# A change to a kernel

A Trainium2 kernel in Tile. Each change is traced through the code before it is run; then its result is given, and at the end why.

## The inputs

From the reference program:

~~~python
D_MODEL = 1024
BATCH = 1
SEQ = 512
DEPTH = 2
N_MIXERS = 2
POOL_WINDOWS = (2, 4, 8, 16)
N_POOL_GROUPS = len(POOL_WINDOWS)
POOL_GROUP_DIM = D_MODEL // N_POOL_GROUPS
HEAD_DIM = 64
N_HEADS = D_MODEL // HEAD_DIM
DIL_CONFIGS = ((128, 1), (512, 4), (2048, 16))
N_DIL_GROUPS = len(DIL_CONFIGS)
ATTN_WIDTH = N_HEADS * HEAD_DIM
QKV_WIDTH = N_DIL_GROUPS * 3 * ATTN_WIDTH
D_FF = 2816
MACARON_WEIGHT = 0.5
ALPHA = (2.0 * DEPTH) ** 0.25
BETA = (8.0 * DEPTH) ** -0.25
LN_EPS = 1e-5
MASK_VALUE = -1e30
RET_HEADS = 4
RET_DK = 64
RET_DV = 128
RET_CHUNK = 128
RET_THETA = 10000.0
DSA_HEADS = 8
DSA_KV_HEADS = 2
DSA_DH = 64
DSA_ROT = DSA_DH // 4
ROPE_THETA = 500000.0
IDX_HEADS = 4
IDX_DH = 64
IDX_ROT = IDX_DH // 4
TOPK_MAX = 256
Q_BLOCK = 128
GLA_HEADS = 4
GLA_DK = 64
GLA_DV = 128
GLA_RANK = 16
GLA_TAU = 16.0
GLA_CHUNK = 64
N_BRANCH = 3
RMS_EPS = 1e-6
RET_W = RET_HEADS * RET_DV
DSA_W = DSA_HEADS * DSA_DH
GLA_W = GLA_HEADS * GLA_DV
_drawn_inputs = setup_inputs
def setup_inputs(seed=0):
    out = dict(first_inputs(seed))
    for name, value in second_inputs(seed + 1).items():
        if name != "x":
            out[name + "_2"] = value
    return out
def setup_inputs(seed=0):
    import zlib
    import numpy as np
    out = dict(_drawn_inputs(seed))
    spreads = {}
    factors = {'pre_norm_2': 5.792,
     'post_norm_2': 8.0,
     'gla_w_lr_2': 8.0,
     'gla_b_lr_2': 49.888,
     'w_br_dsa_2': 4.236}
    for name, (base, spread) in spreads.items():
        noise = np.random.default_rng([zlib.crc32(name.encode()), seed]).standard_normal(out[name].shape)
        drawn = base * np.exp(spread * noise) if base else spread * noise
        out[name] = jnp.asarray(drawn.astype(out[name].dtype))
    for name, factor in factors.items():
        out[name] = (out[name] * factor).astype(out[name].dtype)
    return out
~~~

## The kernel

This version passes the check below. Parts that the changes do not touch are left out, as marked.

~~~python
import math
import numpy as np
import concourse.bass as bass
import concourse.tile as tile
from concourse import mybir
F32 = mybir.dt.float32
F32R = mybir.dt.float32r
I32 = mybir.dt.int32
AF = mybir.ActivationFunctionType
ALU = mybir.AluOpType
PSUM = bass.MemoryType.PSUM
P = 128
S = 512
D = 1024
NT = S // P
KT = D // P
D_FF = 2816
DEPTH = 2
ALPHA = (2.0 * DEPTH) ** 0.25
LN_EPS = 1e-5
RMS_EPS = 1e-6
# ... lines 22 to 45 stand in the diff
                K.nc.sync.dma_start(t[:, :, b:b + x.shape[2]], x)
# ... lines 47 to 69 stand in the diff
        r = self.ready.pop(self.nuse)
        self.nuse += 1
        return r
class K:
    raw_bufs = 2
    split_bufs = 5
    split_ahead = 4
    def __init__(self, tc, ctx):
        self.tc = tc
        self.nc = tc.nc
# ... lines 80 to 85 stand in the diff
        self.pend = []
        self.bgs = []
        self.recent = None
    def bank(self):
# ... lines 90 to 96 stand in the diff
        for f in p:
            f()
    def bg(self, gen, rate):
        self.bgs.append([gen, rate, 0.0])
    def tick(self, w=1.0):
        for e in list(self.bgs):
            e[2] += e[1] * w
            while e[2] >= 1.0:
                e[2] -= 1.0
                try:
                    next(e[0])
                except StopIteration:
                    self.bgs.remove(e)
                    break
# ... lines 111 to 116 left out
    nc.tensor.matmul(ps, s[0], m[0], start=start, stop=False)
    nc.tensor.matmul(ps, s[0], m[1], start=False, stop=False)
    nc.tensor.matmul(ps, s[1], m[0], start=False, stop=stop)
def f1_chunks(w, cols, pair=2):
    k = w.shape[0] // P
    res = []
    i = 0
    while i < len(cols):
        n = 1
        while n < pair and i + n < len(cols) and cols[i + n] == cols[i] + n * P:
            n += 1
        src = w[:, cols[i]:cols[i] + n * P].rearrange("(a p) b -> p a b", p=P)
        res.append((src, [(0, k, j * P, (j + 1) * P) for j in range(n)]))
        i += n
    return res
def f2_chunks(w, k0, k1, c0, c1, kn=4, part=2):
    res = []
    k = k0
    while k < k1:
        n = min(kn, k1 - k)
        src = w[k * P:(k + n) * P, c0:c1].rearrange("(a p) b -> p a b", p=P)
        res.append((src, [(j, min(j + part, n), 0, c1 - c0) for j in range(0, n, part)]))
        k += n
    return res
def all_toks(v):
    return v
def f1_tile(k, act, ps, w, kts, toks=all_toks):
    h, lo = w
    for j, kt in enumerate(kts):
        mm3(k.nc, toks(ps), (h[:, j, :], lo[:, j, :]),
            (toks(act[0][:, kt, :]), toks(act[1][:, kt, :])),
            start=(j == 0), stop=(j == len(kts) - 1))
        k.tick()
def f2(k, st, act_of, kts, ncols, evac, tail=0, after=None):
    nc = k.nc
    n = len(kts)
    ps = [k.bank() for _ in range(NT)]
    i = 0
    body = n - tail
    while i < body:
        h, lo = st.next()
        a = h.shape[1]
        for j in range(a):
            for t in range(NT):
                ah, al = act_of(kts[i + j])
                sl = slice(t * P, (t + 1) * P)
                mm3(nc, ps[t][:, :ncols], (ah[:, sl], al[:, sl]), (h[:, j, :], lo[:, j, :]),
                    start=(i + j == 0), stop=(i + j == n - 1))
                k.tick()
        i += a
    assert i == body
    res = []
    while i < n:
        h, lo = st.next(len(res))
        res.append((i, h, lo))
        i += h.shape[1]
    for t in range(NT):
        for i0, h, lo in res:
            for j in range(h.shape[1]):
                ah, al = act_of(kts[i0 + j])
                sl = slice(t * P, (t + 1) * P)
                mm3(nc, ps[t][:, :ncols], (ah[:, sl], al[:, sl]), (h[:, j, :], lo[:, j, :]),
                    start=(i0 + j == 0), stop=(i0 + j == n - 1))
        k.flush(1)
        evac(t, ps[t])
def f2_tok(k, st, act, nparts, ncols, evac, first=False):
    ws = [st.next(i) for i in range(nparts)]
    held = []
    if first:
        held, k.pend = k.pend, []
# ... lines 187 to 189 left out
        ps = k.bank()
        sl = slice(t * P, (t + 1) * P)
        kt = 0
        for h, lo in ws:
# ... lines 194 to 200 left out
def transpose_x(k, t, src, perm=False):
    nc = k.nc
    for q in range(2):
        ps = k.bank()
# ... lines 205 to 207 left out
        pv = ps.rearrange("p (a b) -> p a b", a=4)
        hi = k.xTh[:, 4 * q:4 * q + 4, t * P:(t + 1) * P]
        lo = k.xTl[:, 4 * q:4 * q + 4, t * P:(t + 1) * P]
# ... lines 211 to 226 left out
    st = pool.tile([P, 2, 6], F32, name="st", tag="st")
# ... lines 228 to 233 left out
    nc.vector.scalar_tensor_tensor(x, x, r, B, op0=ALU.mult, op1=ALU.add)
# ... lines 235 to 237 left out
def load_gb(k, pool, a, i, j, tags=("G", "B")):
    G = pool.tile([P, D], F32, name="G", tag=tags[0])
    B = pool.tile([P, D], F32, name="B", tag=tags[1])
    k.nc.sync.dma_start(G, a["ln_gain"][i, j:j + 1, :].to_broadcast([P, D]))
    k.nc.sync.dma_start(B, a["ln_bias"][i, j:j + 1, :].to_broadcast([P, D]))
    return G, B
# ... lines 244 to 247 left out
def f1_first(k, st, n, perm=False):
    ws = [st.next(i) for i in range(n)]
    pss = [k.bank() for _ in range(n)]
    for i in range(n):
        if i == n - 1:
            k.flush()
        f1_tile(k, (k.xTh, k.xTl), pss[i], ws[i], range(KT), half_toks(0, perm))
# ... lines 255 to 315 stand in the diff
PAD = 8
def pool_plan(a):
    res = []
    for g in POOL_ORDER:
        res += f1_chunks(a["pool_w_in"][0], [2 * g * P, (2 * g + 1) * P])
    wg = a["pool_w_group"][0].rearrange("g (a p) b -> p (g a) b", p=P)
    res.append((wg, [(2 * g, 2 * g + 2, 0, 256) for g in POOL_ORDER]))
    for c in range(2):
        for k0 in (4, 0):
            res += f2_chunks(a["pool_w_out"][0], k0, k0 + 4, c * 512, (c + 1) * 512)
    return res
def pool_mixer(k, st, a, lnj):
    nc, tc = k.nc, k.tc
    with tc.tile_pool(name="pm", bufs=1, reuse_waits="tile") as pl, \
            tc.tile_pool(name="pmt", bufs=2, reuse_waits="tile") as tp:
        G, B = load_gb(k, pl, a, 0, lnj)
# ... lines 332 to 336 left out
        W = S + 2 * PAD
# ... lines 338 to 341 left out
        def mix(g, f, u):
            hw = POOL_WINDOWS[g] // 2
            s, lo, hi = u, 0, W
            d = 0
            for lev in range(g + 1):
                n = tp.tile([P, W], F32, name="s", tag="s", bufs=3)
                if lev == 0:
                    a0, a1 = 1, 0
                else:
                    a0 = a1 = 1 << (lev - 1)
                lo, hi = lo + a0, hi - a1
# ... lines 353 to 363 left out
        first = f1_first(k, st, 4)
# ... lines 365 to 390 left out
        cs = slice(c * 512, (c + 1) * 512)
# ... lines 392 to 399 left out
HD = 64
# ... lines 401 to 406 left out
    res = np.full((NT, P, 512), MASKED, np.float64)
# ... lines 408 to 423 left out
    res = []
# ... lines 425 to 428 left out
    res = []
    for g in (1, 2):
        c = dil_cols(g, 2, j * 256)
        src = w[:, c:c + 256].rearrange("(a p) b -> p a b", p=P)
        res.append((src, [(0, 4, 0, 256), (4, 8, 0, 256)]))
    return res
DIL_ORDER = (("qk", 0), ("v", 0), ("qk", 1), ("qk", 2), ("v", 1), ("qk", 3), ("qk", 4), ("v", 2),
# ... lines 436 to 438 left out
    res = []
# ... lines 440 to 444 left out
def dilated_mixer(k, st, a, lnj):
    nc, tc = k.nc, k.tc
    slopes = alibi_slopes()
    with tc.tile_pool(name="dmo", bufs=1, reuse_waits="tile") as po:
        oT = [po.tile([P, S], F32, name=f"oT{i}") for i in range(KT)]
        with tc.tile_pool(name="dm", bufs=1, reuse_waits="tile") as pl, \
                tc.tile_pool(name="dmq", bufs=2, reuse_waits="tile") as pq, \
                tc.tile_pool(name="dmt", bufs=2, reuse_waits="tile") as tp:
# ... lines 453 to 499 left out
            def make_qk(hp):
                first = f1_first(k, st, 4, True) if hp == 0 else {}
                res = {}
                for j, (g, which) in enumerate(DIL_TILES):
# ... lines 504 to 508 left out
                    nm = f"{'qkv'[which]}{g}"
# ... lines 510 to 512 left out
                    pv = ps.rearrange("p (r l) -> p r l", r=4)
# ... lines 514 to 521 left out
                    else:
                        t = pq.tile([P, 2, S], F32, name=nm, tag=nm)
                        for hh in range(2):
                            rows, other = slice(hh * HD, (hh + 1) * HD), slice((1 - hh) * HD, (2 - hh) * HD)
# ... lines 526 to 531 left out
                for c0, c1 in ((0, 4), (4, 5)):
                    ps = k.bank()
                    for c in range(c0, c1):
                        nc.tensor.transpose(ps[:, (c - c0) * P:(c - c0 + 1) * P], vt[:, c * P:(c + 1) * P], k.ident)
                    nc.scalar.activation(v[:, c0:c1, :, :HD],
                                         ps[:, :(c1 - c0) * P].rearrange("p (c h e) -> p c h e", h=2, e=HD), AF.Copy)
                qk[hp] = ([res[f"q{g}"] for g in range(N_DIL)], [res[f"k{g}"] for g in range(N_DIL)], v)
            def attend(hp):
                q, kk, v0 = qk.pop(hp)
                units = [(i, hh) for i in range(NT) for hh in range(2)]
                sc, pr, pt, on = {}, {}, {}, {}
                def products(i):
# ... lines 544 to 551 stand in the diff
                            nc.tensor.matmul(ps[g - 1][r * 32:(r + 1) * 32, 256:],
                                             q[g][:, r * P + i * 32:r * P + (i + 1) * 32],
                                             kk[g][:, :, r * P:(r + 1) * P],
                                             start=True, stop=True, tile_position=(0, r * 32))
                    return ps
                def scores(u):
                    i, hh = units[u]
                    if hh == 0:
                        sc[i] = products(i)
                    ps = sc[i]
                    s = tp.tile([P, 512], F32, name="sc", tag="sc")
                    far = slice(256 + hh * P, 256 + (hh + 1) * P)
                    for g, (c0, c1, x) in enumerate(((0, 256, ps[hh][:, :256]), (256, 384, ps[0][:, far]),
# ... lines 565 to 579 left out
                def weigh(u):
                    i, hh = units[u]
# ... lines 582 to 627 left out
            with tc.tile_pool(name="dmlt", bufs=2, reuse_waits="tile") as pz:
                G, B = load_gb(k, pq, a, 1, lnj, ("k1", "k2"))
                def split(kt):
                    nc.scalar.activation(k.xTh[:, kt, :], oT[kt], AF.Copy)
                    nc.vector.tensor_tensor(k.xTl[:, kt, :], oT[kt], f32(k.xTh[:, kt, :]), ALU.subtract)
# ... lines 633 to 650 left out
ROT = ((10000.0, 32), (500000.0, 8))
BR_RET, BR_DSA, BR_GLA = 0, 1, 2
def merge_plan(a, l, b, w):
    res = []
# ... lines 655 to 665 left out
    res = tok(IN["ret_v"])
    for k0 in (0, 4):
        rows = slice(k0 * P, (k0 + 4) * P)
        src = [w[rows, c:c + n].rearrange("(a p) b -> p a b", p=P)
               for c, n in ((IN["idx_q"], IDX_N), (IN["gla_a"], 16))]
# ... lines 671 to 691 left out
    for n, B in enumerate(GLA_NEAR):
# ... lines 693 to 699 left out
def rope_tables(k, a):
# ... lines 701 to 704 left out
    with tc.tile_pool(name="rope", bufs=1, reuse_waits="tile") as pl:
# ... lines 706 to 737 left out
def rope(k, T, t, src, dst, H, which):
    nc = k.nc
    half = ROT[which][1]
    off = 0 if which == 0 else 32
    s = src.rearrange("p (h e) -> p h e", e=64)
    d = dst.rearrange("p (h e) -> p h e", e=64)
    n4 = 4 * H * half
    tmp = T.s2("rp")[:, :n4] if n4 <= S else T.s4("rp").rearrange("p a b -> p (a b)")[:, :n4]
    tmp = tmp.rearrange("p (a b) -> p a b", a=4)
    c, n = [x[:, t:t + 1, off:off + half].to_broadcast([P, H, half]) for x in (k.cos, k.sin)]
    x1, x2 = s[:, :, :half], s[:, :, half:2 * half]
    m = [tmp[:, i, :].rearrange("p (h e) -> p h e", e=half) for i in range(4)]
    for o, x, y in ((m[0], x1, c), (m[1], x2, n), (m[2], x2, c), (m[3], x1, n)):
# ... lines 751 to 797 stand in the diff
    ss = pool.tile([P, 2], F32, name="ss", tag="ss")
    sq = pool.tile([P, 512], F32, name="sqx", tag="sqx")
    for c in range(2):
        nc.scalar.activation(sq, x[:, c * 512:(c + 1) * 512], AF.Square, accum_out=ss[:, c:c + 1])
    nc.vector.tensor_tensor(z, x, mod[1], ALU.mult)
    ve = pool.tile([P, 1], F32, name="ve", tag="ve")
    nc.vector.tensor_tensor(ve, ss[:, 0:1], ss[:, 1:2], ALU.add)
    nc.vector.tensor_scalar(ve, ve, 1.0 / D, RMS_EPS, op0=ALU.mult, op1=ALU.add)
    r = pool.tile([P, 1], F32, name="rstd", tag="rstd")
    nc.gpsimd.tensor_tensor(r, ve, k.mhalf[:, :1], ALU.pow)
    nc.vector.scalar_tensor_tensor(z, z, r, mod[0], op0=ALU.mult, op1=ALU.add)
    return lambda: transpose_x(k, t, z)
def branch_T(k, on, n, bh, bl):
    nc = k.nc
    ps = k.bank()
    for j in range(4):
        nc.tensor.transpose(ps[:, j * P:(j + 1) * P], on[:, j * P:(j + 1) * P], k.ident)
    pv = ps.rearrange("p (a b) -> p a b", a=4)
    h, lo = bh[:, :, n * P:(n + 1) * P], bl[:, :, n * P:(n + 1) * P]
    nc.scalar.activation(h, pv, AF.Copy)
    nc.vector.tensor_tensor(lo, pv, f32(h), ALU.subtract)
def head_norm_gate(k, T, po, gate, n, bh, bl):
# ... lines 820 to 834 left out
    for h in range(RH):
        cs = slice(h * P, (h + 1) * P)
# ... lines 837 to 841 left out
class Slots:
    def __init__(self, k, n8, n4, n2, ctx):
        mk = lambda nm, b: ctx.enter_context(k.tc.tile_pool(name=nm, bufs=b, reuse_waits="tile"))
        self.p8, self.p4, self.p2, self.p = mk("s8", n8), mk("s4", n4), mk("s2", n2), mk("sm", 4)
    def s8(self, name, dt=F32):
        return self.p8.tile([P, 4, S], dt, name=name, tag="s8")
    def s4(self, name, dt=F32):
        return self.p4.tile([P, 2, S], dt, name=name, tag="s4")
    def s2(self, name, dt=F32):
        return self.p2.tile([P, S], dt, name=name, tag="s2")
    def small(self, n, name):
        return self.p.tile([P, n], F32, name=name, tag=name)
    def tile(self, shape, dt, name, tag, bufs=2):
        return self.p.tile(shape, dt, name=name, tag=tag, bufs=bufs)
def stacked(k, T, o, heads, flip, alloc):
    nc = k.nc
    o2 = alloc("st").rearrange("p (h s e) -> p h s e", s=2, e=64)
    ov = o.rearrange("p (h e) -> p h e", e=64)
    res = alloc("sT").rearrange("p (h e) -> p h e", e=P)
    for h0, h1, hi in ((0, flip, 0), (flip, heads, 1)):
        if h1 > h0:
            nc.scalar.activation(o2[:, h0:h1, hi, :], ov[:, h0:h1, :], AF.Copy)
            nc.vector.tensor_tensor(o2[:, h0:h1, 1 - hi, :], ov[:, h0:h1, :], f32(o2[:, h0:h1, hi, :]), ALU.subtract)
    yield
    yield
    for c in range(0, heads, 4):
        ps = k.bank().bitcast(F32R)
        for h in range(4):
            nc.tensor.transpose(ps[:, h * P:(h + 1) * P], o2[:, c + h, :, :].rearrange("p s e -> p (s e)"), k.ident_r)
        nc.scalar.activation(res[:, c:c + 4, :], ps.rearrange("p (h e) -> p h e", e=P), AF.Copy)
        yield
    return res
# ... lines 874 to 898 stand in the diff
    def tile(self, shape, dt, name, tag):
        return self.T.s2(name, dt) if shape[1] == S else self.T.small(shape[1], "n" + name)
def select(k, T, iq, ik, iw, eq):
    nc = k.nc
    for i in range(1, NT):
        n = (i + 1) * P
        q = yield from stacked(k, T, iq[:, i, :], 4, 4, lambda nm: T.s2(nm, F32R))
        sc = T.s2("isc")
        for h in range(4):
            ps = k.bank()
            stacked_scores(k, ps, q[:, h, :], ik, 0, n)
# ... lines 910 to 921 left out
        for _ in range(TOPK // 8):
# ... lines 923 to 929 left out
def key_values(k, T, kt, v, before, fade=None):
    nc = k.nc
    ps = k.bank()
# ... lines 933 to 937 left out
    st = T.s2("kv").rearrange("p (h s e) -> p h s e", h=2, s=2)
    pv = ps[:, :2 * P].rearrange("p (h e) -> p h e", h=2)
    for p in range(2):
        rows, other = slice(p * 64, p * 64 + 64), slice(64 - p * 64, 128 - p * 64)
# ... lines 942 to 966 left out
        ts = slice(n * P, (n + 1) * P)
        ps = [k.bank(), k.bank()]
# ... lines 969 to 981 left out
    fin = iter(())
# ... lines 983 to 998 left out
    for _ in fin:
        yield
def wait(n):
    for _ in range(n):
# ... lines 1003 to 1007 left out
        ps = k.bank()
# ... lines 1009 to 1016 left out
    bc = T.s4("bc")
# ... lines 1018 to 1020 left out
def gla(k, T, aT, wlr, bcol, qk, v, gate_of, bh, bl):
    nc = k.nc
    bc = yield from gla_scan(k, T, aT, wlr, bcol)
# ... lines 1024 to 1031 left out
    V = nc.vector
# ... lines 1033 to 1053 left out
        kk, q = [qk[:, i:i + 2, :].rearrange("p i (n e) -> p (i n) e", e=2 * B) for i in (2, 0)]
# ... lines 1055 to 1062 left out
        cs, ts = slice(c0, c0 + 6), slice(c0 * 64, c0 * 64 + 384)
# ... lines 1064 to 1077 left out
    W = []
# ... lines 1079 to 1083 left out
        rows = slice(p * 64, p * 64 + 64)
# ... lines 1085 to 1087 left out
    for li in range(len(GLA_NEAR)):
        nxt, queries = level(GLA_NEAR[li + 1] if li + 1 < len(GLA_NEAR) else 32)
        if li == 1:
            yield from wait(5)
        ps = k.bank()
# ... lines 1093 to 1107 left out
    for segs, B in (([(0, 32, 32), (64, 96, 32)], 64), ([(0, 64, 64)], 0)):
# ... lines 1109 to 1111 left out
        per = 512 // (4 * m)
        ps = [k.bank() for _ in range(NT // per)]
# ... lines 1114 to 1126 left out
    kt, st = [], [None]
    for n in range(NT - 1):
        ps = k.bank()
# ... lines 1130 to 1138 left out
    gate = gate_of()
    while gate is None:
        yield
        gate = gate_of()
# ... lines 1143 to 1147 left out
def sparse_attention(k, T, dq, ks, v, gate, eq, bh, bl):
    nc = k.nc
    units = [(i, h) for i in range(NT) for h in range(8)]
    pr, pt, ov, q = {}, {}, {}, {}
# ... lines 1152 to 1156 left out
        ps = k.bank()
# ... lines 1158 to 1170 left out
        ps = k.bank()
# ... lines 1172 to 1194 left out
        ts = slice(i * P, (i + 1) * P)
# ... lines 1196 to 1200 left out
    ahead = iter(())
    for s in range(len(units) + 5):
        if s % 8 == 3 and s // 8 + 1 < NT:
            ahead = turn_q(s // 8 + 1)
# ... lines 1205 to 1209 left out
def merge(k, st, T, bh, bl, y, first):
    nc = k.nc
    for fp in range(4):
# ... lines 1213 to 1219 left out
        h, lo = st.next()
        for j in range(2):
            f = 2 * fp + j
            ps = k.bank()
            cs = slice(j * P, (j + 1) * P)
            f1_tile(k, (bh, bl), ps, (h[:, :, cs], lo[:, :, cs]), range(4))
            yf = y[f // 4][:, f % 4, :]
            if first:
                nc.vector.scalar_tensor_tensor(yf, th[j], 1.0, ps, op0=ALU.add, op1=ALU.mult)
            else:
                nc.vector.scalar_tensor_tensor(th[j], th[j], 1.0, ps, op0=ALU.add, op1=ALU.mult)
                nc.vector.tensor_tensor(yf, yf, th[j], ALU.add)
def b2_layer(k, st, a, l, T, P4, GP, xd, out):
    nc, tc = k.nc, k.tc
    V = nc.vector
    xT = (k.xTh, k.xTl)
    def keep(dst, func=AF.Copy):
        return lambda t, ps: nc.scalar.activation(dst[:, t, :], ps, func)
# ... lines 1238 to 1244 stand in the diff
        o = T.s2("io")
        nc.scalar.activation(o[:, :320], ps[:, :320], AF.Copy)
        V.tensor_scalar(iw[:, t, :], ps[:, 320:324], 0.5 * 0.125, None, op0=ALU.mult)
        V.tensor_copy(o[:, 384:400], ps[:, 324:340])
        rope(k, T, t, o[:, :320], o[:, :320], 5, 1)
        if t:
            nc.gpsimd.tensor_copy(iq[:, t, :], o[:, :256])
        def later():
            b = k.bank()
            nc.tensor.transpose(b[:16, :P], o[:, 384:400], k.ident)
            V.tensor_copy(aT[:16, t * P:(t + 1) * P], b[:16, :P])
        two_sided(k, o[:, 256:320], ik, t, 1, lambda n: T.s2("ik2", F32R)[:, :n], k.pend.append)
# ... lines 1257 to 1260 left out
    def turn_in(o, dst, t, n=4):
        def later():
            b = k.bank()
            for j in range(n):
                nc.tensor.transpose(b[:, j * P:(j + 1) * P], o[:, j * P:(j + 1) * P], k.ident)
            nc.scalar.activation(dst[:, :n, t * P:(t + 1) * P], b[:, :n * P].rearrange("p (a b) -> p a b", a=n), AF.Copy)
        k.pend.append(later)
    def evac_rqk(t, ps):
# ... lines 1269 to 1271 left out
        ov = o.rearrange("p (h e) -> p h e", e=64)
# ... lines 1273 to 1282 left out
        ps = k.bank()
# ... lines 1284 to 1292 left out
    box = {}
    k.bg(gla(k, T, aT[:16, :], wlr, k.cols["gla_b_lr_2"][:, 2 * l:2 * l + 2], gqk, gv, lambda: box.get("g"), gh, gl), 0.22)
    gla_bg = k.bgs[-1]
    merge(k, st, T, rh, rl, y, True)
    gg = T.s8("gg")
    f2_tok(k, st, xT, 4, 512, keep(gg, AF.Silu))
# ... lines 1299 to 1305 stand in the diff
        rope(k, T, t, dq[:, t, :], dq[:, t, :], 8, 1)
    f2_tok(k, st, xT, 4, 512, evac_dq)
    def evac_dkv(t, ps):
        o = T.s2("ko")[:, :P]
        nc.scalar.activation(o, ps[:, :P], AF.Copy)
        nc.scalar.activation(dv[:, t, :, :], ps[:, P:256].rearrange("p (g e) -> p g e", g=2), AF.Copy)
        rope(k, T, t, o, o, 2, 1)
        two_sided(k, o, dk, t, 2, lambda n: T.s2("dk2", F32R)[:, :n], k.pend.append)
# ... lines 1314 to 1317 left out
        ps = k.bank()
# ... lines 1319 to 1332 left out
    for kt in range(KT):
# ... lines 1334 to 1344 left out
        nc.scalar.activation(sq, ps, AF.Square, accum_out=ss[t][:, c:c + 1])
# ... lines 1346 to 1351 left out
    def evac1(t, ps):
# ... lines 1353 to 1359 left out
        for c, src in enumerate((yo[t], y1)):
            cs = slice(c * 512, (c + 1) * 512)
# ... lines 1362 to 1369 left out
    f2(k, st, act, list(range(KT)), 512, evac1, tail=KT)
    return nextmod
class Rest:
    pass
def program(tc, a, out):
    from contextlib import ExitStack
    with ExitStack() as ctx:
        k = K(tc, ctx)
        nc = k.nc
        plan = []
        for i in range(DEPTH):
            for n in ("ffn1", None, "ffn2"):
# ... lines 1382 to 1388 stand in the diff
        bridge = ctx.enter_context(tc.tile_pool(name="bridge", bufs=1, side="right", reuse_waits="tile"))
        k.bridge = bridge.tile([P, D], F32, name="bridge")
        xctx = ExitStack()
        xp = xctx.enter_context(tc.tile_pool(name="x", bufs=1, side="right", reuse_waits="tile"))
        k.x = [xp.tile([P, D], F32, name=f"x{t}") for t in range(NT)]
        k.ident = k.const.tile([P, P], F32, name="ident")
        nc.scalar.dma_start(k.ident, a["c_ident"])
        for t in range(NT):
            if t == 2:
                st.load(1)
            nc.sync.dma_start(k.x[t], a["x"][0, t * P:(t + 1) * P, :])
        k.ident_r = k.const.tile([P, P], F32R, name="ident_r")
# ... lines 1401 to 1403 left out
        k.xTh = k.const.tile([P, KT, S], F32R, name="xTh")
        k.xTl = k.const.tile([P, KT, S], F32R, name="xTl")
        dram = ctx.enter_context(tc.tile_pool(name="dram", bufs=1, space=bass.MemoryType.DRAM))
        xd = [[dram.tile([P, D], F32, name=f"xd{l}_{t}") for t in range(NT)] for l in range(DEPTH)]
        md = [dram.tile([1, 3 * D], F32, name=f"md{l}") for l in range(DEPTH)]
# ... lines 1409 to 1411 left out
        mctx = ExitStack()
        def early():
            for _ in range(4):
                yield
            load_cols(k, a)
            k.ones = k.const.tile([P, P], F32R, name="ones_r")
            nc.scalar.activation(k.ones, k.ident, AF.Copy, scale=0.0, bias=1.0)
# ... lines 1419 to 1432 stand in the diff
            for i in range(3):
                nc.gpsimd.dma_start(k.mod[i], md[0][:, i * D:(i + 1) * D].to_broadcast([P, D]))
        def to_b2(pool, t):
            nc.sync.dma_start(xd[0][t], k.x[t])
            z = k.bridge if t == NT - 1 else pool.tile([P, D], F32, name="z", tag="z")
            return modulated_norm(k, z, pool, t, k.mod, k.x[t])
        k.bg(early(), 0.09)
        for i in range(DEPTH):
            dilated = i % 2 == 1
            last = i == DEPTH - 1
            ffn(k, st, a, "ffn1", i, 0, to_xT(k, dilated))
# ... lines 1444 to 1453 left out
        R = Rest()
        bp = ctx.enter_context(tc.tile_pool(name="b2", bufs=1, reuse_waits="tile"))
# ... lines 1456 to 1463 left out
        R.late8 = bp.tile([P, P], U8, name="late8")
        k.reset = bp.tile([P, S], U8, name="reset")
        with tc.tile_pool(name="b2t", bufs=1, reuse_waits="tile") as tp:
# ... lines 1467 to 1473 left out
        R.eq = bp.tile([P, 1152], U8, name="eq")
        R.iw = bp.tile([P, NT, 4], F32, name="iw")
        R.dv = bp.tile([P, NT, 2, 64], F32, name="dv")
        R.xd, R.md = xd, md
        GP = bp.tile([P, D], F32, name="GP")
# ... lines 1479 to 1481 left out
        T = Slots(k, *SLOTS, ctx)
        for l in range(DEPTH):
            mod = b2_layer(k, st, a, l, T, R, GP, xd[l], out if l == DEPTH - 1 else None)
            if mod is not None:
                GP = mod[2]
# ... lines 1487 to 1490 left out
    rows = k.const.tile([P, P], F32, name="rows")
    cols = k.const.tile([P, 24], F32, name="cols")
    n = 0
    k.cols = {}
# ... lines 1495 to 1498 left out
        k.cols[name] = cols[:, n:n + m]
        n += m
    ps = k.bank()
# ... lines 1502 to 1533 left out
~~~

## The check

Each version is built for the chip and then run in the instruction-level simulator with its race detector on. The run must end, and the outputs must be finite and agree with the reference within bounds. A version can fail by a data race, a semaphore race, a deadlock, NaN or inf, wrong values, a read of memory that it has not written, or a refusal by the build. The simulator fills memory that was never written with NaN and refuses most reads of bytes that still belong to an earlier tile. Tile gives a tile its slot at its first write; tiles of one tag take their slots in the order in which the code first writes them, while other ready work may be reordered; a deadlock over slots is found when the kernel is built.

## Change 1, to the kernel above

~~~diff
--- before.py
+++ after.py
@@ -22,24 +22,60 @@
 def f32(ap):
     return ap.bitcast(F32)
 POOL_EVERY = 5
+class Units:
+    def __init__(self, units):
+        self.units = units
+    def order(self):
+        res = []
+        for u in range(len(self.units)):
+            res.append((u, "b11"))
+            if u:
+                res.append((u - 1, "t4"))
+            res.append((u, "b21"))
+            if u:
+                res.append((u - 1, "b22"))
+            res += [(u, n) for n in ("t2", "t1", "t3")]
+        return res + [(len(self.units) - 1, n) for n in ("b22", "t4")]
 class Stream:
-    def __init__(self, K, chunks, ahead):
+    def __init__(self, K, plan, ahead):
         self.K = K
-        self.chunks = chunks
-        self.parts = [(ci, p) for ci, (_, ps) in enumerate(chunks) for p in ps]
+        self.chunks = []
+        self.parts = []
+        for c in plan:
+            n = len(self.chunks)
+            if isinstance(c, Units):
+                for first, second in c.units:
+                    self.chunks += [(first, 0), (second, 1)]
+                for u, what in c.order():
+                    own = (n + 2 * u, n + 2 * u + 1)
+                    self.parts.append((own, what, {"t4": own[:1], "b22": own[1:]}.get(what, ())))
+                continue
+            src, ps = c
+            self.chunks.append((src, 0))
+            self.parts += [((n,), p, (n,) if i == len(ps) - 1 else ()) for i, p in enumerate(ps)]
+        self.place = []
+        count = [0, 0]
+        for _, q in self.chunks:
+            self.place.append(count[q])
+            count[q] += 1
+        self.gone = [set(), set()]
+        self.left = [0, 0]
         self.raw = {}
+        self.sums = {}
         self.ready = {}
         self.nload = 0
         self.nsplit = 0
         self.nuse = 0
         self.ahead = ahead
-    def load(self, upto):
+    def load(self, upto=None):
         K = self.K
-        while self.nload < min(upto, len(self.chunks)):
-            src, _ = self.chunks[self.nload]
+        while self.nload < len(self.chunks) and (upto is None or self.nload < upto):
+            src, q = self.chunks[self.nload]
+            if q and K.wraw2 is None or self.place[self.nload] >= self.left[q] + K.raw_bufs:
+                return
             srcs = src if isinstance(src, list) else [src]
             a, b = srcs[0].shape[1], sum(x.shape[2] for x in srcs)
-            t = K.wraw.tile([P, a * b], F32, name="wraw", tag="wraw")
+            t = (K.wraw2 if q else K.wraw).tile([P, a * b], F32, name="wraw", tag="wraw")
             t = t.rearrange("p (a b) -> p a b", a=a)
             b = 0
             for x in srcs:
@@ -47,23 +83,51 @@
                 b += x.shape[2]
             self.raw[self.nload] = t
             self.nload += 1
+    def block(self, own, what):
+        K = self.K
+        first, second = [self.raw.get(c) for c in own]
+        n = (second if first is None else first).shape[1] // 2
+        b11, b21 = (None, None) if first is None else (first[:, :n], first[:, n:])
+        b12, b22 = (None, None) if second is None else (second[:, :n], second[:, n:])
+        add = K.nc.gpsimd.tensor_tensor
+        if what == "t2":
+            t3 = K.wsum.tile([P, n * b11.shape[2]], F32, name="wsum", tag="wsum").rearrange("p (a b) -> p a b", a=n)
+            self.sums[own] = t3
+            add(t3, b22, b12, ALU.subtract)
+            add(b11, t3, b11, ALU.add)
+        elif what == "t1":
+            add(b12, b22, b11, ALU.subtract)
+        elif what == "t4":
+            add(b21, b21, b11, ALU.subtract)
+        return {"b11": b11, "b21": b21, "b22": b22, "t1": b12, "t2": b11, "t4": b21, "t3": self.sums.get(own)}[what]
     def split(self, upto):
         K = self.K
         nc = K.nc
         while self.nsplit < min(upto, len(self.parts)):
-            ci, (a0, a1, b0, b1) = self.parts[self.nsplit]
-            self.load(ci + K.raw_bufs)
-            raw = self.raw[ci][:, a0:a1, b0:b1]
-            a, b = a1 - a0, b1 - b0
+            own, what, done = self.parts[self.nsplit]
+            self.load()
+            if isinstance(what, str):
+                raw = self.block(own, what)
+            else:
+                a0, a1, b0, b1 = what
+                raw = self.raw[own[0]][:, a0:a1, b0:b1]
+            a, b = raw.shape[1], raw.shape[2]
             h = K.wh.tile([P, a * b], F32R, name="wh", tag="wh")
             lo = K.wl.tile([P, a * b], F32R, name="wl", tag="wl")
             h = h.rearrange("p (a b) -> p a b", a=a)
             lo = lo.rearrange("p (a b) -> p a b", a=a)
             nc.scalar.activation(h, raw, AF.Copy)
-            (nc.gpsimd if self.nsplit % POOL_EVERY == 1 else nc.vector).tensor_tensor(lo, raw, f32(h), ALU.subtract)
+            pool = self.nsplit % POOL_EVERY == 1 and not isinstance(what, str)
+            (nc.gpsimd if pool else nc.vector).tensor_tensor(lo, raw, f32(h), ALU.subtract)
             self.ready[self.nsplit] = (h, lo)
-            if self.nsplit + 1 == len(self.parts) or self.parts[self.nsplit + 1][0] != ci:
-                del self.raw[ci]
+            if what == "t3":
+                del self.sums[own]
+            for c in done:
+                q = self.chunks[c][1]
+                del self.raw[c]
+                self.gone[q].add(self.place[c])
+                while self.left[q] in self.gone[q]:
+                    self.left[q] += 1
             self.nsplit += 1
     def next(self, held=0):
         self.split(self.nuse + min(self.ahead, self.K.split_bufs - held))
@@ -80,6 +144,7 @@
         sp = lambda n, b, **k: ctx.enter_context(tc.tile_pool(name=n, bufs=b, **k))
         self.const = sp("const", 1)
         self.wraw = sp("wraw", self.raw_bufs)
+        self.wraw2 = self.wsum = None
         self.wh = sp("wh", self.split_bufs)
         self.wl = sp("wl", self.split_bufs)
         self.ps = sp("ps", 8, space=PSUM)
@@ -90,7 +155,8 @@
         return self.ps.tile([P, 512], F32, name="bank", tag="bank")
     def pin(self, t):
         if self.recent is not None:
-            self.nc.gpsimd.tensor_copy(t[:1, :1], f32(self.recent[:1, :1]))
+            r = self.recent
+            self.nc.gpsimd.tensor_copy(t[:1, :1], f32(r[:1, 0, :1] if len(r.shape) == 3 else r[:1, :1]))
     def flush(self, keep=0):
         n = max(0, len(self.pend) - keep)
         p, self.pend = self.pend[:n], self.pend[n:]
@@ -255,61 +321,147 @@
     for i in range(n):
         f1_tile(k, (k.xTh, k.xTl), pss[i], ws[i], range(KT), half_toks(1, perm))
     return dict(enumerate(pss))
-FF_HALVES = ((0, 12), (12, 22))
-def ffn_plan(wg, wu, wd, tail, pair=2):
+FF_PARTS = ((0, 3), (3, 6), (6, 9), (9, 11))
+HS = S // 2
+def ffn_plan(wg, wu, wd, pair=2):
     res = []
-    for f0, f1 in FF_HALVES:
-        for f in range(f0, f1, 2):
-            cols = [f * P, (f + 1) * P]
-            n = 2 if f else pair
-            res += f1_chunks(wg, cols, n) + f1_chunks(wu, cols, n)
+    chunk = lambda w, u: w[:, u * 256:(u + 1) * 256].rearrange("(a p) b -> p a b", p=P)
+    for u0, u1 in FF_PARTS:
+        if u0 == 0:
+            res += f1_chunks(wg, [0, P], pair) + f1_chunks(wu, [0, P], pair)
+        res.append(Units([(chunk(wg, u), chunk(wu, u)) for u in range(max(u0, 1), u1)]))
         for c in range(2):
-            res += f2_chunks(wd, f0, f1, c * 512, (c + 1) * 512)
+            res += f2_chunks(wd, 2 * u0, 2 * u1, c * 512, (c + 1) * 512)
     return res
-def ffn(k, st, a, name, i, lnj, post, tail=8):
+def token_sums(k, pool, tmp):
+    nc = k.nc
+    V, G = nc.vector, nc.gpsimd
+    blk = lambda x, i, j: x[:, 4 * j:4 * j + 4, i * HS:(i + 1) * HS]
+    res = {f"a{i + 1}{j + 1}": (blk(k.xTh, i, j), blk(k.xTl, i, j)) for i in range(2) for j in range(2)}
+    full = {}
+    for n, eng in (("a21", V), ("a22", G), ("a11", V), ("a12", G)):
+        h, lo = res[n]
+        full[n] = tmp(n, F32).rearrange("p (a b) -> p a b", a=4)
+        eng.tensor_tensor(full[n], f32(h), f32(lo), ALU.add)
+    a11, a12, a21, a22 = [full[n] for n in ("a11", "a12", "a21", "a22")]
+    for n, o, x, y, op in (("s1", a22, a21, a22, ALU.add), ("s3", a21, a11, a21, ALU.subtract),
+                           ("s2", a11, a22, a11, ALU.subtract), ("s4", a12, a12, a11, ALU.subtract)):
+        V.tensor_tensor(o, x, y, op)
+        h = pool.tile([P, 4, HS], F32R, name=n + "h")
+        lo = pool.tile([P, 4, HS], F32R, name=n + "l")
+        nc.scalar.activation(h, o, AF.Copy)
+        V.tensor_tensor(lo, o, f32(h), ALU.subtract)
+        res[n] = (h, lo)
+    return res
+def ffn(k, st, a, name, i, lnj, post, tail=4):
+    from contextlib import ExitStack
     nc, tc = k.nc, k.tc
-    with tc.tile_pool(name="ff", bufs=1, reuse_waits="tile") as pl, \
-            tc.tile_pool(name="fft", bufs=2, reuse_waits="tile") as tp, \
-            tc.tile_pool(name="ffa", bufs=12, reuse_waits="tile") as ap_:
-        for half, (f0, f1) in enumerate(FF_HALVES):
-            if half == 1:
-                G, B = load_gb(k, pl, a, i, lnj)
-            acts = {}
-            for f in range(f0, f1, 2):
-                gs, first = [], {}
-                if f == 0:
-                    first = f1_first(k, st, 4)
-                for j in range(4):
-                    if j in first:
-                        ps = first[j]
-                    else:
-                        ps = k.bank()
-                        f1_tile(k, (k.xTh, k.xTl), ps, st.next(), range(KT))
-                    if j < 2:
-                        g = tp.tile([P, S], F32, name="g", tag="g", bufs=3)
-                        nc.scalar.activation(g, ps, AF.Silu)
-                        gs.append(g)
-                    else:
-                        v = tp.tile([P, S], F32, name="v", tag="v")
-                        nc.vector.scalar_tensor_tensor(v, gs[j - 2], 0.5, ps, op0=ALU.mult, op1=ALU.mult)
-                        h = ap_.tile([P, S], F32R, name="ah", tag="ah")
-                        lo = ap_.tile([P, S], F32R, name="al", tag="al")
-                        nc.scalar.activation(h, v, AF.Copy)
-                        nc.vector.tensor_tensor(lo, v, f32(h), ALU.subtract)
-                        acts[f + j - 2] = (h, lo)
-                        k.recent = lo
+    V = nc.vector
+    with ExitStack() as ctx:
+        sp = lambda n, b, c=ctx: c.enter_context(tc.tile_pool(name=n, bufs=b, reuse_waits="tile"))
+        fa, ft = sp("ffa", 6), sp("fft", 2)
+        units = ExitStack()
+        k.wraw2, k.wsum, fs = sp("wraw2", k.raw_bufs, units), sp("wsum", 1, units), sp("ffs", 1, units)
+        tmp = lambda n, dt: fa.tile([P, 2 * S], dt, name=n, tag="act")
+        tp2 = lambda n, b=2: ft.tile([P, S], F32, name=n, tag=n, bufs=b)
+        acts, A = {}, {}
+        def new_acts(u):
+            acts[u] = [tmp(n, F32R).rearrange("p (a b) -> p a b", a=2) for n in ("ah", "al")]
+        def factor(u, v, o):
+            h, lo = [o(x) for x in acts[u]]
+            nc.scalar.activation(h, v, AF.Copy)
+            V.tensor_tensor(lo, v, f32(h), ALU.subtract)
+            k.recent = lo
+        def first_unit():
+            ps = f1_first(k, st, 4)
+            A.update(token_sums(k, fs, tmp))
+            new_acts(0)
+            for j in range(2):
+                g = tp2("ta")
+                nc.scalar.activation(g, ps[j], AF.Silu)
+                ps[j] = g
+            for j in range(2):
+                V.scalar_tensor_tensor(ps[j], ps[j], 0.5, ps[2 + j], op0=ALU.mult, op1=ALU.mult)
+                factor(0, ps[j], lambda x: x[:, j, :])
+        def product(bank, name, first=False, last=False):
+            h, lo = st.next()
+            ah, al = A[name]
+            for j in range(2):
+                cs = slice(j * P, (j + 1) * P)
+                o = bank[:, j * HS:(j + 1) * HS]
+                for kt in range(4):
+                    for n, (x, y) in enumerate(((h, ah), (h, al), (lo, ah))):
+                        nc.tensor.matmul(o, x[:, kt, cs], y[:, kt, :], start=first and j == kt == n == 0,
+                                         stop=last and kt == 3 and n == 2, skip_group_check=True)
+                    k.tick(0.5)
+        def unit(u, before):
+            R, C = {}, {}
+            b = k.bank()
+            product(b, "a11", first=True)
+            p1 = tp2("ta")
+            nc.scalar.activation(p1, b, AF.Copy)
+            before(0)
+            ba = k.bank()
+            product(ba, "a12", first=True, last=True)
+            V.tensor_tensor(p1, p1, ba, ALU.add)
+            nc.scalar.activation(p1, p1, AF.Silu)
+            before(1)
+            product(b, "s2")
+            u2 = tp2("tb")
+            nc.scalar.activation(u2, b, AF.Copy)
+            bc = k.bank()
+            product(bc, "s1", first=True)
+            product(b, "s3")
+            u3 = tp2("tc")
+            nc.scalar.activation(u3, b, AF.Copy)
+            c22 = u3
+            V.tensor_tensor(c22, u3, bc, ALU.add)
+            return b, bc, p1, u2, c22
+        def rest(u, s, step):
+            b, bc, g1, u2, c22 = s
+            if u not in acts:
+                new_acts(u)
+            half = lambda n: lambda x: x[:, :, n * HS:(n + 1) * HS]
+            two = lambda x: x.rearrange("p (a b) -> p a b", a=2)
+            if step == 0:
+                product(b, "a22", last=True)
+                g2 = tp2("td", 1)
+                nc.scalar.activation(g2, b, AF.Silu)
+                V.scalar_tensor_tensor(c22, g2, 0.5, c22, op0=ALU.mult, op1=ALU.mult)
+                factor(u, two(c22), half(1))
+            else:
+                product(bc, "s4", last=True)
+                V.tensor_tensor(u2, u2, bc, ALU.add)
+                V.scalar_tensor_tensor(u2, g1, 0.5, u2, op0=ALU.mult, op1=ALU.mult)
+                factor(u, two(u2), half(0))
+        for part, (u0, u1) in enumerate(FF_PARTS):
+            fin = part == len(FF_PARTS) - 1
+            if u0 == 0:
+                first_unit()
+            held = None
+            for u in range(max(u0, 1), u1):
+                s = unit(u, (lambda step: None) if held is None else (lambda step: rest(*held, step)))
+                held = (u, s)
+            rest(*held, 1)
+            rest(*held, 0)
+            if fin:
+                units.close()
+                k.wraw2 = k.wsum = None
+                pl, tp = sp("ff", 1), sp("ffl", 2)
             for c in range(2):
                 cs = slice(c * 512, (c + 1) * 512)
-                fin = half == 1 and c == 1
+                if fin and c == 1:
+                    G, B = load_gb(k, pl, a, i, lnj)
                 def evac(t, ps):
                     x = k.x[t]
-                    if half == 0:
-                        nc.vector.scalar_tensor_tensor(x[:, cs], x[:, cs], ALPHA, ps, op0=ALU.mult, op1=ALU.add)
+                    if part == 0:
+                        V.scalar_tensor_tensor(x[:, cs], x[:, cs], ALPHA, ps, op0=ALU.mult, op1=ALU.add)
                     else:
-                        nc.vector.tensor_tensor(x[:, cs], x[:, cs], ps, ALU.add)
-                    if fin:
+                        V.tensor_tensor(x[:, cs], x[:, cs], ps, ALU.add)
+                    if fin and c == 1:
                         k.pend.append(layer_norm_tile(k, tp, t, G, B, post))
-                f2(k, st, acts.get, list(range(f0, f1)), 512, evac, tail=tail if fin else 0)
+                act = lambda kt: [x[:, kt % 2, :] for x in acts[kt // 2]]
+                f2(k, st, act, list(range(2 * u0, 2 * u1)), 512, evac, tail=tail if fin and c == 1 else 0)
         k.recent = None
 POOL_WINDOWS = (2, 4, 8, 16)
 POOL_ORDER = (3, 2, 1, 0)
@@ -544,8 +696,9 @@
                     ps = [k.bank(), k.bank()]
                     ts, ks = slice(i * P, (i + 1) * P), slice(i * P, i * P + 256)
                     for hh in range(2):
+                        nc.tensor.matmul(ps[hh][:, :256], q[0][hh][:, ts], kk[0][1 + hh][:, ks], start=True, stop=False)
+                    for hh in range(2):
                         rows = slice(hh * HD, (hh + 1) * HD)
-                        nc.tensor.matmul(ps[hh][:, :256], q[0][hh][:, ts], kk[0][1 + hh][:, ks], start=True, stop=False)
                         nc.tensor.matmul(ps[hh][:, :256], q[0][hh][rows, ts], kk[0][0][rows, ks], start=False, stop=True)
                     for g in (1, 2):
                         for r in range(4):
@@ -751,47 +904,43 @@
         nc.vector.tensor_tensor(o, x, y, ALU.mult)
     nc.vector.tensor_tensor(d[:, :, :half], m[0], m[1], ALU.subtract)
     nc.vector.tensor_tensor(d[:, :, half:2 * half], m[2], m[3], ALU.add)
-def ada(k, a, l, mod, alloc):
+def ada(k, a, l, out, alloc):
     nc = k.nc
     W = 256
-    for i in range(3):
-        nc.gpsimd.memset(mod[i], 0.0)
-        nc.gpsimd.dma_start(mod[i][0:1, :], a["ada_b_2"][l:l + 1, i * D:(i + 1) * D])
     w3 = a["ada_w_2"][l].rearrange("(a p) b -> p a b", p=P)
-    yield
     for j in range(3 * D // W):
-        m = mod[j * W // D][:, j * W % D:j * W % D + W]
+        i, c = j * W // D, j * W % D
+        m, row = alloc("adam", F32), alloc("adar", F32)
+        nc.gpsimd.memset(m, 0.0)
+        nc.gpsimd.dma_start(m[0:1, :], a["ada_b_2"][l:l + 1, j * W:(j + 1) * W])
+        if i:
+            nm = "pre_norm_2" if i == 1 else "post_norm_2"
+            nc.gpsimd.dma_start(row[0:1, :], a[nm][l:l + 1, c:c + W])
         for q in range(4):
-            w = alloc("adaw", F32).rearrange("p (a b) -> p a b", a=2)
-            k.pin(w[:, 0, :])
+            w = alloc("adaw", F32)
+            k.pin(w)
+            w = w.rearrange("p (a b) -> p a b", a=2)
             nc.gpsimd.dma_start(w, w3[:, 2 * q:2 * q + 2, j * W:(j + 1) * W])
-            for i in range(2):
-                kt = 2 * q + i
-                nc.vector.scalar_tensor_tensor(m, w[:, i, :], k.cols["c_2"][:, kt:kt + 1], m,
+            for n in range(2):
+                kt = 2 * q + n
+                nc.vector.scalar_tensor_tensor(m, w[:, n, :], k.cols["c_2"][:, kt:kt + 1], m,
                                                op0=ALU.mult, op1=ALU.add)
             yield
-    for j in range(6):
-        m = mod[j // 2][:, (j % 2) * 512:(j % 2 + 1) * 512]
         h, lo = alloc("adah", F32R), alloc("adal", F32R)
         nc.scalar.activation(h, m, AF.Copy)
         nc.vector.tensor_tensor(lo, m, f32(h), ALU.subtract)
-        g = None
-        if j >= 2:
-            g = alloc("adag", F32)
-            nm = "pre_norm_2" if j < 4 else "post_norm_2"
-            nc.gpsimd.dma_start(g, a[nm][l:l + 1, (j % 2) * 512:(j % 2 + 1) * 512].to_broadcast([P, 512]))
-        yield
         yield
         yield
         ps = k.bank()
-        nc.tensor.matmul(ps, k.ones, h, start=True, stop=False)
-        nc.tensor.matmul(ps, k.ones, lo, start=False, stop=True)
-        if j < 2:
-            nc.vector.tensor_copy(m, ps)
-        elif j < 4:
-            nc.vector.scalar_tensor_tensor(m, ps, 1.0, g, op0=ALU.add, op1=ALU.mult)
+        nc.tensor.matmul(ps[:, :W], k.ones, h, start=True, stop=False)
+        nc.tensor.matmul(ps[:, :W], k.ones, lo, start=False, stop=True)
+        if i == 0:
+            nc.vector.tensor_copy(row[0:1, :], ps[0:1, :W])
+        elif i == 1:
+            nc.vector.scalar_tensor_tensor(row[0:1, :], ps[0:1, :W], 1.0, row[0:1, :], op0=ALU.add, op1=ALU.mult)
         else:
-            nc.vector.tensor_tensor(m, ps, g, ALU.mult)
+            nc.vector.tensor_tensor(row[0:1, :], ps[0:1, :W], row[0:1, :], ALU.mult)
+        nc.gpsimd.dma_start(out[:, j * W:(j + 1) * W], row[0:1, :])
         yield
 def modulated_norm(k, z, pool, t, mod, x):
     nc = k.nc
@@ -874,25 +1023,23 @@
 def two_sided(k, o, dst, t, groups, alloc, later):
     nc = k.nc
     W = groups * P
-    o2 = alloc(W + groups * 64)
-    hv = o2[:, :W].rearrange("p (g s e) -> p g s e", s=2, e=64)
-    ov = o.rearrange("p (g e) -> p g e", e=64)
-    for i in range(2):
-        nc.scalar.activation(hv[:, :, i, :], ov, AF.Copy)
-    nc.vector.tensor_tensor(o2[:, W:].rearrange("p (g e) -> p g e", e=64), ov, f32(hv[:, :, 0, :]), ALU.subtract)
+    o2 = alloc(2 * W)
+    hv, lv = [o2[:, i * W:(i + 1) * W].rearrange("p (g s e) -> p g s e", s=2, e=64) for i in range(2)]
+    ov = o.rearrange("p (g e) -> p g e", e=64).unsqueeze(2).to_broadcast([P, groups, 2, 64])
+    nc.scalar.activation(hv, ov, AF.Copy)
+    nc.vector.tensor_tensor(lv, ov, f32(hv), ALU.subtract)
     def turn():
         ps = k.bank().bitcast(F32R)
         ts = slice(t * P, (t + 1) * P)
-        for g in range(groups):
+        for g in range(2 * groups):
             nc.tensor.transpose(ps[:, g * P:(g + 1) * P], o2[:, g * P:(g + 1) * P], k.ident_r)
-        nc.tensor.transpose(ps[:groups * 64, W:W + P], o2[:, W:], k.ident_r)
-        nc.scalar.activation(dst[0][:, :, ts], ps[:, :W].rearrange("p (g e) -> p g e", g=groups), AF.Copy)
-        nc.vector.tensor_copy(dst[1][:groups * 64, ts], ps[:groups * 64, W:W + P])
+        pv = ps[:, :2 * W].rearrange("p (i g e) -> p i g e", i=2, g=groups)
+        nc.scalar.activation(dst[0][:, :, ts], pv[:, 0], AF.Copy)
+        nc.vector.tensor_copy(dst[1][:, :, ts], pv[:, 1])
     later(turn)
 def stacked_scores(k, ps, q, ks, g, n):
-    k.nc.tensor.matmul(ps[:, :n], q, ks[0][:, g, :n], start=True, stop=False)
-    rows = slice(g * 64, g * 64 + 64)
-    k.nc.tensor.matmul(ps[:, :n], q[rows, :], ks[1][rows, :n], start=False, stop=True)
+    for i in range(2):
+        k.nc.tensor.matmul(ps[:, :n], q, ks[i][:, g, :n], start=i == 0, stop=i == 1)
 class Norm:
     def __init__(self, T):
         self.T = T
@@ -1238,7 +1385,7 @@
     rv = T.s8("rv")
     f2_tok(k, st, xT, 4, 512, keep(rv), first=True)
     iq, aT = T.s4("iq").rearrange("p a (b c) -> p (a b) c", c=256), T.s2("aT")
-    ik = T.s2("ikh", F32R).unsqueeze(1), T.s2("ikl", F32R)
+    ik = T.s2("ikh", F32R).unsqueeze(1), T.s2("ikl", F32R).unsqueeze(1)
     iw = P4.iw
     eq = [P4.late8] + [P4.eq[:, o:o + (i + 1) * P] for i, o in ((1, 0), (2, 256), (3, 640))]
     def evac_idx(t, ps):
@@ -1299,7 +1446,7 @@
     box["g"] = gg
     gla_bg[1] = 0.5
     dq = T.s8("dq")
-    dk = T.s4("dkh", F32R), T.s2("dkl", F32R)
+    dk = T.s4("dkh", F32R), T.s4("dkl", F32R)
     dv = P4.dv
     def evac_dq(t, ps):
         nc.scalar.activation(dq[:, t, :], ps, AF.Copy, scale=0.125)
@@ -1382,7 +1529,7 @@
                 if n is None:
                     plan += pool_plan(a) if i % 2 == 0 else dil_plan(a)
                 else:
-                    plan += ffn_plan(*(a[f"{n}_w_{w}"][i] for w in ("gate", "up", "down")), 8, 2 if plan else 1)
+                    plan += ffn_plan(*(a[f"{n}_w_{w}"][i] for w in ("gate", "up", "down")), 2 if plan else 1)
         for l in range(DEPTH):
             plan += b2_plan(a, l)
         st = Stream(k, plan, k.split_ahead)
@@ -1419,14 +1566,10 @@
             yield
             rope_tables(k, a)
             yield
-            for l in range(DEPTH):
-                with tc.tile_pool(name="ada", bufs=1, side="right", reuse_waits="tile") as ap_:
-                    mod = [ap_.tile([P, D], F32, name=f"modn{i}", tag=f"modn{i}") for i in range(3)]
-                    tags = {"adag": "adaw"}
-                    yield from ada(k, a, l, mod, lambda n, dt: ap_.tile(
-                        [P, 512], dt, name=n, tag=tags.get(n, n), bufs=2 if tags.get(n, n) == "adaw" else 1))
-                    for i in range(3):
-                        nc.gpsimd.dma_start(md[l][:, i * D:(i + 1) * D], mod[i][0:1, :])
+            with tc.tile_pool(name="ada", bufs=1, side="right", reuse_waits="tile") as ap_:
+                for l in range(DEPTH):
+                    yield from ada(k, a, l, md[l], lambda n, dt: ap_.tile(
+                        [P, 512 if n == "adaw" else 256], dt, name=n, tag=n, bufs=2 if n == "adaw" else 1))
         def begin_mod():
             mp = mctx.enter_context(tc.tile_pool(name="mod0", bufs=1, side="right", reuse_waits="tile"))
             k.mod = [mp.tile([P, D], F32, name=f"mod{i}") for i in range(3)]
~~~

### Trace

1. Hunks in order.
   - `Units`/`Stream`: paired chunks, two raw queues (`wraw`, `wraw2`), in-place block sums, tag `wsum`.
   - `K`: `wraw2 = wsum = None`.
   - `pin`: accepts a 3-D `recent`.
   - `ffn_plan`, `token_sums`, `ffn`: a seven-product scheme, four parts, reshaped pools `ffa`, `fft`, and new pools `wraw2`, `wsum`, `ffs`, `ffl`.
   - Dilated `products`: two matmuls reordered.
   - `ada`: 256-column rows written straight to `md`.
   - `two_sided`/`stacked_scores`: the low half is doubled too.
   - `ikl` is unsqueezed and `dkl` moves to tag `s4`.
   - Program: the plan call and the `ada` pool.

2. Is the algebra right? B11 and B21 are the gate rows, B12 and B22 the up rows.
   - `add(t3, b22, b12, SUBTRACT)` gives T3. `add(b11, t3, b11, ADD)` gives T2 = B22-B12+B11.
   - `t1` = B22-T2 = B12-B11. `t4` = B21-T2, the negated T4, so adding its product is right.
   - Tokens: s1 = A21+A22, s3 = A11-A21. s2 reads `a22`, which now holds s1, giving s1-A11. s4 = A12-s2.
   - Bank b: A11·B11, then +s2·t2 (U2), then +s3·t3 (U3), then +A22·t4, which is gate on tokens 256–511.
   - `bc`: s1·t1, added to U3 for up on the second half. Then +s4·b22, added to U2 for up on the first half.
   - p1+`ba` is gate on the first half. All four quarters are correct.

3. Does the use order match `order()`? For u=1 the parts are b11, b21, t2, t1, t3, and the products are a11, a12, s2, s1, s3.
   - For u=2: b11, t4(1), b21, b22(1), t2, t1, t3. The code runs a11, `before(0)` = a22 of unit 1, a12, `before(1)` = s4 of unit 1, then s2, s1, s3.
   - At the end `rest(*held, 1)` takes b22 and `rest(*held, 0)` takes t4. `held` still names the previous unit during the call. They agree.

4. Are the raw blocks alive at each use? b11 is split before t2 overwrites it, b12 before nothing needs its old value, and b21 before t4.
   - In the middle, t4 frees the first chunk and then b22 frees the second. At the end b22 comes first.
   - `block` takes n from whichever chunk remains, and t4 touches only `first`.
   - `first(u)` is admitted when its place is below `left[0]+2`. b11(2) needs unit 0 of the list gone, which t4 did two parts before.
   - t2(2) needs `second(2)`, admitted after b22(0). Every load follows the splits that free its slot, so no slot cycle forms there.

5. Can a split reach a unit while `wraw2` is None? The last `next` before an ffn splits at most up to nuse+4, which is three of the four plain first-unit parts.
   - The fifth part is reached inside `f1_first`, after `wraw2` is opened.
   - At `units.close()` every unit part has been consumed, and the following chunks have q=0.

6. PSUM: `start=first and j == kt == n == 0` clears the bits of the whole bank once. The j=1 columns then find clear bits and overwrite.
   - The Trainium skill's PSUM page says a matmul without the flag overwrites clear bits and adds to set ones, and permits a synchronised mid-group read.
   - Live banks peak at four or five of eight: b and bc of u-1, then b, ba and bc of u. Later products into b add to set bits, as wanted.

7. Slots of `act` (6): four token sums, then acts 0 (two tiles). Acts 1 and 2 reuse the sums after s4 is split. Part 1 needs part 0's tiles, whose last matmul reads are in the `f2` emitted before it.
   - The last part has n=4 and tail=4, so body=0 and `assert i == body` holds.
   - `recent` is always the newest written `lo`. `r[:1, 0, :1]` lies in the written half.

8. `ada`: i = j//4, c = (j%4)·256.
   - `row[0:1]` is written by DMA or by the `tensor_copy` before its read. `m` is memset, then row 0 takes the bias.
   - Each `scalar_tensor_tensor` has at most one PSUM tensor input. Twelve slices of 256 cover the 3072 columns of `md`.

9. Bytes per partition in the first ffn, with `ada` open:
   - xTh/xTl 32768, wraw 16384, wh+wl 40960, x 16384, bridge 4096 = 110592.
   - ffa 24576, fft 14336, wraw2 16384, wsum 4096, ffs 32768 = 92160.
   - ada 8192. Together 210944.
   - ident, ident_r, ones, rows and cols add 2144, giving 213088. The rope tables add about 1280, giving about 214400.
   - The Trainium skill's SBUF page gives 224 KiB active and about 208 KiB (212992) usable with the 16 KiB descriptor scratch. The sum is over that by about 1.4 KB, and inside the 229376 active bytes.
   - Whether this build reserves the full scratch is not printed. This space question stays open and is the main risk.
   - `mod0` (12288) replaces ada in the last ffn, and its opening point is left out.

10. `two_sided`: alloc(2W) is 256 or 512 columns and fits an `s2` tile. The transposes fill at most 512 columns, one bank.
    - `dst[1][:, :, ts]` matches both `ikl` unsqueezed and `dkl` [P,2,S]. The extra low·low term only refines the scores.
    - `dkl` holds one more `s4` slot. `SLOTS` is left out, so that count cannot be formed.

11. Dilated reorder: the two starts go to separate banks. Each group is finished before the column-256 starts in the same bank, so clearing bits there harms nothing.

12. Weighing: arithmetic, order, bits and lifetimes close. The open points are the byte total of step 9 (a refusal by the build if exactly 208 KiB is enforced) and the `s4` count (a deadlock). The riskiest new access is the in-place T2 over `b11`, closed by `order()` placing b11 ahead of t2. A pass is expected, narrowly, with a refusal for space as the main alternative.

Verdict before the run: it passes the check (chance of passing: 60 in 100).

### Result

The version was refused by the build.

~~~text
ValueError: Not enough space for pool "ada" with 8 kb per partition, max_allocated=0 in MemoryType.SB. There was 6.46875 kb per partition left
  Pool allocated at kernel.py:1569
  line 1674, in kernel: program(tc, args, out)
  line 1523, in program: with ExitStack() as ctx:
~~~

## Trying a fix

Step 9 found this space shortage. Pool "ada" asks for 8 kb: 4 for `adaw`, 1 each for four other tags. The message leaves 6.46875 kb. The repair must save 1.53125 kb; `h` and `lo`, needed only after the weights are consumed, can take `adaw` slots.

~~~diff
--- before.py
+++ after.py
@@ -927,5 +927,5 @@
                                                op0=ALU.mult, op1=ALU.add)
             yield
-        h, lo = alloc("adah", F32R), alloc("adal", F32R)
+        h, lo = [alloc("adaw", F32R)[:, :W] for _ in range(2)]
         nc.scalar.activation(h, m, AF.Copy)
         nc.vector.tensor_tensor(lo, m, f32(h), ALU.subtract)
~~~

The pool falls to 6 kb, below 6.46875. The two factors take both `adaw` slots after the weight reads, and the next weights wait only for matmuls already emitted, so no slot cycle forms. The hidden risk is `mod0`: its 12 kb would not fit if `begin_mod` is called while the unit pools of the last ffn are open. The `s4` count of step 10 is open too. A pass is somewhat more likely than not. Chance of passing: 56 in 100.

The patched version was refused by the build.

~~~text
ValueError: Not enough space for pool "ffs" with 32 kb per partition, max_allocated=0 in MemoryType.SB. There was 26.46875 kb per partition left
  Pool allocated at kernel.py:361
  line 1674, in kernel: program(tc, args, out)
  line 1523, in program: with ExitStack() as ctx:
~~~

### A second try, on top of the first

The first fault is gone, and one it hid now shows: "ffs" asks for 32 kb against 26.46875 left, 5.53125 short. In the first ffn "ada" saw 6.46875 left after "ffs", so 38.46875 stood before it. The difference is 12 kb, the three [P, D] F32 tiles of `mod0`. `begin_mod` is thus likely called, in left-out lines, ahead of the last ffn, whose new unit pools leave no room. `k.mod` is first read in `to_b2`, in the last part, after `units.close()` has freed 52 kb. The repair must open `mod0` there. That keeps every buffer of the new scheme, while cutting `raw_bufs` or the factor tiles would change it. The call of `begin_mod` then only marks the tiles as due.

~~~diff
--- before.py
+++ after.py
@@ -1572,4 +1572,6 @@
                         [P, 512 if n == "adaw" else 256], dt, name=n, tag=n, bufs=2 if n == "adaw" else 1))
         def begin_mod():
+            k.mod = None
+        def open_mod():
             mp = mctx.enter_context(tc.tile_pool(name="mod0", bufs=1, side="right", reuse_waits="tile"))
             k.mod = [mp.tile([P, D], F32, name=f"mod{i}") for i in range(3)]
@@ -1577,4 +1579,6 @@
                 nc.gpsimd.dma_start(k.mod[i], md[0][:, i * D:(i + 1) * D].to_broadcast([P, D]))
         def to_b2(pool, t):
+            if k.mod is None:
+                open_mod()
             nc.sync.dma_start(xd[0][t], k.x[t])
             z = k.bridge if t == NT - 1 else pool.tile([P, D], F32, name="z", tag="z")
~~~

Without `mod0`, 38.46875 kb stand before "ffs" again. At the first `to_b2` call the closed pools have returned 52 kb, while `G`, `B` and the norm tiles take likely some 20, so 12 kb fit. Risks: a left-out read of `k.mod` before `to_b2`, an order of right-side pools that the later opening breaks, and the extra `s4` slot of `dkl`. A pass is somewhat likelier than not. Chance of passing: 66 in 100.

The patched version passed the check.

The run confirms that both pools now fit; the patched version was not run on a chip. The patch cures the fault, though the call site of `begin_mod` is not printed: the first try named it as a risk and the second inferred it from the 12 kb. Whether the left-out lines read `k.mod` elsewhere is not printed either. It gives up loading `mod0` before the first norm, and the first try lets the next `adaw` loads wait for the matmuls. `mod0` could also open just after `units.close()`.

## Why change 1 failed

Pools open at the same time must fit together in the usable bytes of a partition. That a pool must fit comes from the messages; the roughly 208 KiB usable limit comes from the Trainium skill's SBUF page.

`early()` opens `ada` on its seventh step, which at 0.09 a tick is tick 78. `f1_first` gives the first 64 and each `product` of unit 1 gives 4, so the pool opens during that unit's fourth product, while the first `ffn`'s unit pools are open. Before the change `ffn` had no `wraw2`, `wsum` or `ffs`, and both `ada` and `mod0` fitted beside it.

The second fault follows the same rule: a pool opened early for a later reader counts against every pool opened in between.

On a chip. The build refuses this version, so no program exists and nothing reaches a chip.

The trace in hindsight. Step 9 had the first fault in hand and step 12 gave it away. It summed about 214400 bytes against 212992, then wrote "Whether this build reserves the full scratch is not printed" and left the question open.

The SBUF page states that about 208 KiB is usable after the descriptor scratch. That figure should have decided the forecast as a refusal by the build, since step 9's 213088 bytes, without the rope tables, are already above it.

Taking 208 KiB as the limit, the first message implies 206368 bytes in use before `ada`, and step 9's terms, unrounded, add up to 206176. The 192-byte gap is consistent with small constants it did not add, such as `k.mhalf`; this is an inference. Added constants only make the sum worse, so the conclusion could not flip.

Step 9 also wrote that `mod0` (12288) replaces `ada` in the last ffn, but did not sum it. With `mod0` in place of the 8192 bytes of `ada` its total would be about 218500, a larger excess than the one it found, should `mod0` be open beside the unit pools. The first try's run showed that case.

Step 4's "b12 before nothing needs its old value" is garbled. The `t3` difference reads b12, and `t2` is ordered before `t1` overwrites it. Its "two parts before" is miscounted: in `order()` the t4 of unit 0 stands six parts before b11(2), which leaves its conclusion unchanged.

The `s4` deadlock named in step 12 is no fault: the patched version keeps that line and passes.

To carry over. When a change adds or enlarges pools, add the bytes of every pool open together with them, background pools and pools opened early for a later stage included, for each such moment, and compare with the usable SBUF figure the skill page gives; a sum above it is a forecast of refusal, not an open question.
